# A change to a kernel

A Trainium2 kernel in Tile. Each change is traced through the code before it is run; then its result is given, and at the end why.

## The inputs

From the reference program:

~~~python
D_MODEL = 1024
BATCH = 1
SEQ = 512
DEPTH = 2
CHUNK = 64
Q_BLOCK = 128
N_MIXERS = 2
MEM_LEN = 256
MEM_WIDTH = D_MODEL // 4
MEM_HEADS = 4
MEM_HEAD_DIM = MEM_WIDTH // MEM_HEADS
TOKEN_WIDTH = D_MODEL - MEM_WIDTH
MIX_WIDTH = TOKEN_WIDTH + MEM_WIDTH
DIFF_HEAD_DIM = 64
DIFF_HEADS = TOKEN_WIDTH // (2 * DIFF_HEAD_DIM)
DIFF_PROJ = 3 * TOKEN_WIDTH + MEM_WIDTH
GLA_HEADS = 4
GLA_V_DIM = TOKEN_WIDTH // GLA_HEADS
GLA_K_DIM = GLA_V_DIM // 2
GLA_GATE_RANK = 16
GLA_GATE_TAU = 16.0
GLA_PROJ = 2 * GLA_HEADS * GLA_K_DIM + 2 * TOKEN_WIDTH + GLA_GATE_RANK + MEM_WIDTH
REL_BUCKETS = 32
REL_MAX_DIST = 128
D_FF = ((8 * D_MODEL // 3 + 127) // 128) * 128
CONV_WIDTH = 3
EPS = 1e-6
N_DIFF_LAYERS = (DEPTH + N_MIXERS - 1) // N_MIXERS
N_GLA_LAYERS = DEPTH // N_MIXERS
kernel_name = 'hybrid_diffattn_gla_memxattn_convffn'
_drawn_inputs = setup_inputs
def setup_inputs(seed: int = 0) -> dict:
    key = jax.random.key(seed)
    ks = jax.random.split(key, 21)
    f32 = jnp.float32
    def nrm(k, shape, scale):
        return jax.random.normal(k, shape, f32) * scale
    def gain(k, shape):
        return 1.0 + 0.05 * jax.random.normal(k, shape, f32)
    return {
        'x': nrm(ks[0], (BATCH, SEQ, D_MODEL), 1.0),
        'mem': nrm(ks[1], (BATCH, MEM_LEN, D_MODEL), 1.0),
        'rel_bias': nrm(ks[2], (REL_BUCKETS, DIFF_HEADS), 0.5),
        'attn_norm': gain(ks[3], (DEPTH, D_MODEL)),
        'ffn_norm': gain(ks[4], (DEPTH, D_MODEL)),
        'mem_norm': gain(ks[5], (DEPTH, D_MODEL)),
        'w_in_diff': nrm(ks[6], (N_DIFF_LAYERS, D_MODEL, DIFF_PROJ), D_MODEL ** -0.5),
        'diff_qk_norm': gain(ks[7], (N_DIFF_LAYERS, 2, DIFF_HEAD_DIM)),
        'diff_lambda': nrm(ks[8], (N_DIFF_LAYERS, 4, DIFF_HEAD_DIM), 0.1),
        'diff_out_norm': gain(ks[9], (N_DIFF_LAYERS, 2 * DIFF_HEAD_DIM)),
        'w_in_gla': nrm(ks[10], (N_GLA_LAYERS, D_MODEL, GLA_PROJ), D_MODEL ** -0.5),
        'gla_gate_w': nrm(ks[11], (N_GLA_LAYERS, GLA_GATE_RANK, GLA_HEADS * GLA_K_DIM), GLA_GATE_RANK ** -0.5),
        'gla_gate_b': nrm(ks[12], (N_GLA_LAYERS, GLA_HEADS * GLA_K_DIM), 0.1),
        'gla_out_norm': gain(ks[13], (N_GLA_LAYERS, GLA_V_DIM)),
        'w_mem_kv': nrm(ks[14], (DEPTH, D_MODEL, 2 * MEM_WIDTH), D_MODEL ** -0.5),
        'mem_qk_norm': gain(ks[15], (DEPTH, 2, MEM_HEAD_DIM)),
        'w_out': nrm(ks[16], (DEPTH, MIX_WIDTH, D_MODEL), MIX_WIDTH ** -0.5),
        'w_up': nrm(ks[17], (DEPTH, D_MODEL, 2 * D_FF), D_MODEL ** -0.5),
        'conv_w': nrm(ks[18], (DEPTH, CONV_WIDTH, 2 * D_FF), CONV_WIDTH ** -0.5),
        'conv_b': nrm(ks[19], (DEPTH, 2 * D_FF), 0.02),
        'w_down': nrm(ks[20], (DEPTH, D_FF, D_MODEL), D_FF ** -0.5),
    }
def setup_inputs(seed=0):
    import zlib
    import numpy as np
    out = dict(_drawn_inputs(seed))
    spreads = {}
    factors = {'mem_norm': 8.0,
     'gla_gate_b': 3.493,
     'gla_out_norm': 12.316,
     'mem_qk_norm': 8.0,
     'conv_b': 2.956}
    for name, (base, spread) in spreads.items():
        noise = np.random.default_rng([zlib.crc32(name.encode()), seed]).standard_normal(out[name].shape)
        drawn = base * np.exp(spread * noise) if base else spread * noise
        out[name] = __import__('jax').numpy.asarray(drawn.astype(out[name].dtype))
    for name, factor in factors.items():
        out[name] = (out[name] * factor).astype(out[name].dtype)
    return out
~~~

## The kernel

This version passes the check below. Parts that the changes do not touch are left out, as marked.

~~~python
import math
from bisect import bisect
from collections import deque
from contextlib import ExitStack
from itertools import cycle
import concourse.bass as bass
import concourse.tile as tile
from concourse import mybir
from concourse._compat import with_exitstack
F32 = mybir.dt.float32
F32R = mybir.dt.float32r
I32 = mybir.dt.int32
AF = mybir.ActivationFunctionType
ALU = mybir.AluOpType
AX = mybir.AxisListType
PSUM = bass.MemoryType.PSUM
DRAM = bass.MemoryType.DRAM
D = 1024
S = 512
KT = D // 128
NB = S // 128
MEM = 256
DFF = 2816
NJ = 2 * DFF // 128
EPS = 1e-6
LAM_INIT = 0.8 - 0.6 * math.exp(-0.3 * 0)
WTILE = 1024
HALVES = (4, 4, 3)
XS = 36
WB = 6
TOGETHER = (((0, 2), (0, 0)), ((0, 3),), ((0, 1), (1, 1)), ((1, 2), (1, 0)), ((1, 3),))
NT = 3 * len(TOGETHER)
VNAMES = ('v0', 'v0', 'v2')
SCRIPT = """
# ... lines 35 to 39 left out
    L4 P2 4.55 P3 1.62 V2 T3 2.27 T4
    L5 M6 s0 V3 b1 2.6 V4 1.3 T5 1.3
    L7 M8 3.5 T6 F0 3.64 b0
    V5 T7 8.42 V6 s1 N5 N4 F1
    L9 V7 P4 b2 4.45 T8 T9 s2 3.0
    L10 V8 3.55 X P5 q0
    L11 b3 V9 T10 4.2
# ... lines 47 to 50 left out
ORDER = (('v', 0), ('qk', 1), ('kv', 0), ('qk', 2), ('vm', 2), ('kv', 1))
GLA = ("""
# ... lines 53 to 71 left out
PASS = ([[(0, (0, 1, 2)), (1, (0, 1, 2)), (2, (0, 1, 2)), (3, (0, 1, 2))],
# ... lines 73 to 75 left out
def _pieces():
    plan = []
    def piece(key, name, i, ks, *ranges):
        plan.append((key, name, i, ks, ranges))
    for l in range(2):
# ... lines 81 to 89 left out
                elif key[0] == "vm":
                    p = key[1]
                    piece(key, w, 0, K8, (1536 + 256 * p, 1792 + 256 * p), (2304, 2560))
                else:
                    p = key[1]
                    piece(key, w, 0, K8, (1536 + 256 * p, 2048 + 256 * p))
        else:
            w = "w_in_gla"
            piece(("gm", 1), w, 0, K8, (2304, 2576))
            for c in range(5):
                piece(("g", c), w, 0, K8, (512 * c, min(512 * c + 512, 2304)))
        for i, part in enumerate(PASS[l]):
            for c, ks in part:
                piece(("o", l, i, c), "w_out", l, ks, (256 * c, 256 * c + 256))
        base = 0
        for nq in HALVES:
            for q in range(base, base + nq):
                ks = (6, 7, 4, 5, 0, 1, 2, 3) if q in SEVEN else K8
                piece(("ua", l, q), "w_up", l, ks, (256 * q, 256 * q + 256))
                piece(("ug", l, q), "w_up", l, K8, (DFF + 256 * q, DFF + 256 * q + 256))
            for c in range(4):
                whole = base + nq == sum(HALVES) and (l == 0 or c == 3)
                piece(("dw" if whole else "dn", l, base, c), "w_down", l, tuple(range(2 * base, 2 * base + 2 * nq)),
                      (256 * c, 256 * c + 256))
            base += nq
    return plan
def _blocks():
    out = []
    for key, name, i, ks, ranges in _pieces():
        w = sum(b - a for a, b in ranges)
        step = WTILE // w
        out.append([(name, i, ks[j:j + step], ranges, w) for j in range(0, len(ks), step)])
    return out
SEVEN = ()
SUMS_AT = {}
TURNS = ('mm', 'mm', 'sm', 'sm', 'lg', 'lg', 'tp', 'tp')
class Filler:
    def __init__(self):
        self.q = deque()
        self.credit = 0.0
    def add(self, cost, fn):
        self.q.append((cost, fn))
    def mark(self, name):
        self.q.append((0.0, name))
    def _pop(self):
        cost, fn = self.q.popleft()
        if isinstance(fn, str):
            return fn
        fn()
        self.credit -= cost
        return None
    def fill(self, us):
        self.credit = min(self.credit, 0.0) + us
        while self.q and (self.credit > 0 or isinstance(self.q[0][1], str)):
            self._pop()
    def need(self, name):
        if any(fn == name for _, fn in self.q):
            credit = self.credit
            while self._pop() != name:
                pass
            self.credit = credit
    def flush(self):
        while self.q:
            self._pop()
        self.credit = 0.0
@with_exitstack
def trunk(ctx, tc, head_d, x_t, mem_t, wpack, cols_a_d, cols_d, conv_d, gate_d, rel_bias, diff_lambda, consts, onehot, out):
    nc = tc.nc
    mm = nc.tensor.matmul
    V, A, G = nc.vector, nc.scalar, nc.gpsimd
    perm = ctx.enter_context(tc.tile_pool(name="perm", bufs=1))
    xs = ctx.enter_context(tc.tile_pool(name="xs", bufs=1))
    wp = ctx.enter_context(tc.tile_pool(name="wp", bufs=2))
    cp = ctx.enter_context(tc.tile_pool(name="cp", bufs=4))
    ps = ctx.enter_context(tc.tile_pool(name="ps", bufs=2, space=PSUM))
    dr = ctx.enter_context(tc.tile_pool(name="dr", bufs=1, space=DRAM))
    ctx.enter_context(tc.manual_schedule(engines={mybir.EngineType.PE}))
    def bank(tag):
        return ps.tile([128, 512], F32, name=f"ps_{tag}", tag=tag)
    def xtile():
        return xs.tile([128, S], F32, name="xt", tag="xs", bufs=XS)
    def split_tiles(pool=None, tag="xs", bufs=XS):
        pool = pool or xs
        return (pool.tile([128, S], F32R, name=tag + "h", tag=tag, bufs=bufs),
                pool.tile([128, S], F32R, name=tag + "l", tag=tag, bufs=bufs))
    def small(name, bufs=None):
        return cp.tile([128, 16], F32, name=name, tag=name, bufs=bufs)
    def blk(b, w=128):
        return slice(w * b, w * b + w)
    C = perm.tile([128, 536], F32, name="C")[:, :512]
    ident = C[:, 0:128]
    MP, MF = C[:, 128:256].bitcast(I32), C[:, 256:384].bitcast(I32)
    eps = perm.tile([128, 1], F32, name="eps")
    V.memset(eps, EPS)
    def transpose(dst, src):
        n = src.shape[0]
        nc.tensor.transpose(dst, src, ident[:n, :n])
    def tables(name):
        tc.keep_in_program_order(A.preload_act_table_set(name))
    def newton(v, y, t):
        V.tensor_mul(t, y, y)
        V.scalar_tensor_tensor(t, t, -0.5, v, op0=ALU.mult, op1=ALU.mult)
        V.scalar_tensor_tensor(y, t, 1.5, y, op0=ALU.add, op1=ALU.mult)
    def rsqrt(src, n, inv, on_dve=False, y=None, later=False):
        v, t = small("rs_v")[:, :n], small("rs_t")[:, :n]
        y = small("rs_y")[:, :n] if y is None else y
        V.tensor_scalar(v, src, inv, EPS, op0=ALU.mult, op1=ALU.add)
        if on_dve:
# ... lines 198 to 208 left out
    plan, blocks, made = _pieces(), _blocks(), []
    at = [0]
    def split_weights(c, raw, hi, lo, pin=False):
        ins = A.copy(hi[:, c], raw[:, c])
        if pin:
            tc.keep_in_program_order(ins)
        V.tensor_sub(lo[:, c], raw[:, c], hi[:, c].bitcast(F32))
    def raw_tile():
        return wp.tile([128, WTILE], F32, name="raw", tag="raw", bufs=3)
    def load_raw(raw, n):
        nc.sync.dma_start(raw[:, :n], wpack[at[0], :, :n])
        at[0] += 1
        return raw
    order = [(i, len(b[2]), b[4]) for i, piece in enumerate(blocks) for b in piece]
    first_of = [sum(len(q) for q in blocks[:i]) for i in range(len(blocks) + 1)]
    done, raw_q = [0], deque()
    def ahead():
        while len(raw_q) < 3 and done[0] + len(raw_q) < len(order):
            _, n, w = order[done[0] + len(raw_q)]
            raw_q.append(load_raw(raw_tile(), n * w))
    def combined(raw, n, plain):
        pairs = n // 2
        full = lambda t: t[:, :512 * pairs].rearrange("p (j i c) -> p j i c", j=pairs, i=4)
        (h0, l0), (h1, l1) = [tuple(wp.tile([128, WTILE], F32R, name=t, tag=t, bufs=WB) for t in ("whi", "wlo"))
                              for _ in range(2)]
        r, wsum, js = full(raw), sum_tile(), pairs - plain
        a12, a22, a11, a21 = (r[:, plain:, i] for i in range(4))
        sv = wsum[:, :512 * js].rearrange("p (i j c) -> p i j c", i=4, j=js)
# ... lines 237 to 258 left out
    def by_seven(i):
        key = plan[i][0]
        return key[0] == "dn" or key[0] == "ua" and key[2] in SEVEN
    def sum_tile():
        return sum_pool[0].tile([128, WTILE], F32, name="wsum", bufs=2)
    def make_block(raws=None):
        i, n, w = order[done[0]]
        if raws is None:
            ahead()
            raw = raw_q.popleft()
        else:
            raw = raws.pop(0)
        done[0] += 1
        while len(made) <= i:
            made.append([])
        if by_seven(i):
            made[i] += combined(raw, n, int(plan[i][0][0] == "ua" and not made[i]))
        else:
            hi, lo = (wp.tile([128, WTILE], F32R, name=t, tag=t, bufs=WB) for t in ("whi", "wlo"))
            split_weights(slice(0, n * w), raw, hi, lo, i == 2)
            made[i] += [(hi[:, blk(j, w)], lo[:, blk(j, w)]) for j in range(n)]
        if raws is None:
            ahead()
    used, sum_pool = [0], [None]
    def weights(key, by_block=False):
        i = used[0]
        assert plan[i][0] == key, (plan[i][0], key)
        limit = first_of[i] + WB if by_block else first_of[min(i + 2, len(plan))]
        while done[0] < min(max(limit, first_of[i + 1]), len(order)):
            make_block()
        used[0] += 1
        parts, made[i] = made[i], None
        return parts
    def freed(i, k):
        if k in [sum(len(b[2]) for b in blocks[i][:j + 1]) - 1 for j in range(len(blocks[i]))] and done[0] < len(order):
            make_block()
    def split(hi, lo, src, gain):
        A.activation(hi, src, AF.Copy, scale=gain)
        V.scalar_tensor_tensor(lo, src, gain, hi.bitcast(F32), op0=ALU.mult, op1=ALU.subtract)
    F = Filler()
    def gemm(sh, sl, nb, key, w, evac, hook=None, late=False, spare=False):
        got, open_ = [], {}
        piece = [q[0] for q in plan].index(key)
        def unit(b, k0, k1):
# ... lines 303 to 314 left out
            if k1 == KT:
                if hook is not None and b == 0:
                    hook()
                evac(b, open_.pop(b))
# ... lines 319 to 323 left out
    def product(p, parts, n, pairs, ids=None, total=None):
        ids = range(len(parts)) if ids is None else ids
        total = len(parts) if total is None else total
        first, last = (ids[0], ids[-1]) if len(ids) == total else (0, total - 1)
        for i in ids:
            (hi, lo), (bh, bl) = parts[i], pairs[i]
            mm(p, hi[:, blk(n)], bh, start=i == first, stop=False)
            mm(p, hi[:, blk(n)], bl, start=False, stop=False)
            mm(p, lo[:, blk(n)], bh, start=False, stop=i == last)
    xT = [None] * KT
    xh, xl = [None] * KT, [None] * KT
    xres = dr.tile([KT, 128, S], F32, name="xres")
    bias_d = dr.tile([6, 640], F32, name="bias_d")
    cols_a = perm.tile([128, 32], F32, name="cols_a")
    cols = perm.tile([128, 26], F32, name="cols")
    cv = [perm.tile([128, 4, NJ], F32, name=f"cv{l}") for l in range(2)]
    nlam = perm.tile([128, 1], F32, name="nlam")
    kmT = [None, perm.tile([128, 2, MEM], F32, name="kmT1")]
    vm = [None, perm.tile([128, 2, MEM], F32, name="vm1")]
    r_x = perm.tile([128, 3, 4], F32, name="r_x")
    r_mem = perm.tile([128, 2], F32, name="r_mem")
    def col(i, t=cols):
        return t[:, i:i + 1]
# ... lines 347 to 354 left out
    def group_norm(pool, y, nb, ng, d, on_dve=False, pin=False):
        ss = small("ss")
        for b in range(0, nb, 2):
            sq = xtile()[:, :2 * ng * d]
            A.activation(sq, y[:, b:b + 2].rearrange("p b n -> p (b n)"), AF.Square)
            ins = V.reduce_sum(ss[:, b * ng:(b + 2) * ng], sq.rearrange("p (g d) -> p g d", d=d), axis=AX.X)
            if pin and b == 0:
                tc.keep_in_program_order(ins)
        r = rsqrt(ss[:, :nb * ng], nb * ng, 1.0 / d, on_dve)
        yv = y.rearrange("p b (g d) -> p (b g) d", d=d)
        V.tensor_mul(yv, yv, r.unsqueeze(2).to_broadcast([128, nb * ng, d]))
    def bias_parts(rb, rs):
        V.tensor_copy(rs[:64, :6], rb)
        V.tensor_sub(rs[32:64, :6], rb[32:64], rs[32:64, :6].bitcast(F32))
    def bias_rows(rs, oh):
        out = []
        for tag, c in (("lg", slice(0, 512)), ("tp", slice(512, 640))):
            p = bank(tag)[:, :c.stop - c.start]
            mm(p, rs, oh[:, c], start=True, stop=True)
            out.append(p[:6])
        return out
    def lam(lv, lp):
        l2 = small("l2", 1)[:, :2]
        lv4 = lv.rearrange("p (a c b) -> p a c b", a=2, c=2)
        V.tensor_mul(lp, lv4[:, :, 0], lv4[:, :, 1])
        V.reduce_sum(l2, lp, axis=AX.X)
        A.activation(l2, l2, AF.Exp)
        V.scalar_tensor_tensor(nlam, l2[:, 1:2], -LAM_INIT, l2[:, 0:1], op0=ALU.add, op1=ALU.subtract)
# ... lines 383 to 385 left out
    def squares(src, acc):
        sq = xtile()
        A.activation(sq, src, AF.Square)
        if acc[0] is not None:
            V.tensor_add(sq, sq, acc[0])
        acc[0] = sq
    def token_rsqrt(tag, sq, nb, y, on_dve=False):
        p, ss = bank(tag), small("ss")[:, :nb]
        for b in range(nb):
            transpose(p[:, blk(b)], sq[:, blk(b)])
        V.reduce_sum(ss, p[:, :128 * nb].rearrange("p (b n) -> p b n", b=nb), axis=AX.X)
        return rsqrt(ss, nb, 1.0 / D, on_dve, y=y)
    def small_vectors():
        for c in (c_dq, c_mq(0), c_mq(1)):
            V.tensor_scalar_mul(c, c, 0.125)
        V.tensor_scalar_mul(c_do, c_do, 1.0 - LAM_INIT)
        for t in range(3):
            V.tensor_scalar_mul(c_go(t), c_go(t), 0.5)
        lam(lv, xtile()[:, 0:128].rearrange("p (a b) -> p a b", a=2))
    E = mybir.EngineType
    load = nc.sync.dma_start
    with tc.tile_pool(name="ini", bufs=1) as ip, tc.manual_schedule(engines={E.Activation, E.DVE, E.Pool, E.SP}):
        rb = ip.tile([64, 6], F32, name="rb")
        rs = ip.tile([128, 128], F32R, name="rs")
        oh_raw = ip.tile([64, 640], F32, name="oh_raw")
        oh = ip.tile([128, 640], F32R, name="oh")
# ... lines 412 to 418 left out
        raws = [ip.tile([128, WTILE], F32, name=f"raw{i}") for i in range(4)]
        for t in (blk(0, S // 2), blk(1, S // 2)):
            A.dma_start(raws[0][:, t], wpack[0, :, t])
        head = ip.tile([128, 32 + S], F32, name="head")
# ... lines 423 to 429 left out
        load(cols_a, cols_a_d)
        at[0] = 4
        load(ident, consts[:, 0:128])
        for i in range(2):
# ... lines 434 to 442 left out
        def operands(k):
            if k % 2 == 0:
                split_w[0] = [wp.tile([128, WTILE], F32R, name=n, tag=n, bufs=WB) for n in ("whi", "wlo")]
            c = blk(k % 2, S)
            hi, lo = split_w[0]
            xh[k], xl[k] = split_tiles()
            if k == 0:
                for t in (blk(0, S // 2), blk(1, S // 2)):
                    V.tensor_copy(hi[:, t], raws[0][:, t])
                V.tensor_sub(lo[:, c], raws[0][:, c], hi[:, c].bitcast(F32))
                for t in (blk(0, S // 2), blk(1, S // 2)):
                    split(xh[0][:, t], xl[0][:, t], xT[0][:, t], col(0, head))
            else:
                split(xh[k], xl[k], xT[k], col(k, head))
                split_weights(c, raws[k // 2], hi, lo)
            parts.append((hi[:, c], lo[:, c]))
            squares(xT[k], acc)
        operands(0)
        for k in range(KT):
# ... lines 462 to 479 left out
            terms = (xh[k], hi), (xh[k], lo), (xl[k], hi)
            full, left, right = slice(0, S), blk(0, S // 2), blk(1, S // 2)
            todo = [(b, i, full) for b in range(NB) for i in range(3)]
            if k == 0:
                todo = [(0, 0, left), (1, 0, left), (0, 0, right), (1, 0, right)] + sorted(
                    [u for u in todo if u[:2] not in ((0, 0), (1, 0))], key=lambda u: u[1])
            for b, i, t in todo:
                xp, w = terms[i]
                mm(first[b][:, t], xp[:, blk(b)], w[:, t], start=k == 0 and i == 0 and t is not right,
                   stop=k == KT - 1 and i == 2)
    for c in range(2):
# ... lines 491 to 497 left out
    def mem_squares():
        for i in range(4):
            squares(memT[i], mem_acc)
        sq = mem_acc[0]
        V.tensor_add(sq[:, 0:256], sq[:, 0:256], sq[:, 256:512])
# ... lines 503 to 505 left out
        def operands(ks=range(KT)):
            if l == 0 and km[0] is None:
                mem_squares()
            if km[0] is None:
                km[0] = xtile().rearrange("p (b n) -> p b n", b=2)
            for k in ks:
                if k % 2 == 0:
                    mh, ml = split_tiles()
                c = blk(k % 2, 256)
                hs[k], ls[k] = mh[:, c], ml[:, c]
                split(hs[k], ls[k], memT[k // 2][:, c], c_mem(l, k))
        def ev(b, p):
            A.activation(km[0][:, b], p[:, :256], AF.Copy, scale=r_mem[:, b:b + 1])
            A.activation(vm[l][:, b], p[:, 256:], AF.Copy, scale=r_mem[:, b:b + 1])
        def keys(tag="lg"):
            F.need(f"kv{l}")
            p = bank(tag)
            for hp in range(2):
                for b in range(2):
                    transpose(p[:, 256 * hp + 128 * b:256 * hp + 128 * b + 128], km[0][:, b, blk(hp)])
            A.activation(kmT[l].rearrange("p a b -> p (a b)"), p, AF.Copy, scale=c_mk(l))
# ... lines 527 to 531 left out
        def __init__(self, pool, l, qm, mix, on_dve):
            self.pool, self.l, self.qm, self.mix, self.on_dve = pool, l, qm, mix, on_dve
            self.live = {}
        def norm(self):
            group_norm(self.pool, self.qm, NB, 4, 64, self.on_dve, self.l == 1)
        def queries(self):
            self.qT = [xtile() for _ in range(2)]
            for hp in range(2):
                p = bank("tp")
                for b in range(NB):
                    transpose(p[:, blk(b)], self.qm[:, b, blk(hp)])
                A.activation(self.qT[hp], p, AF.Copy, scale=c_mq(self.l))
        def logits(self, *blocks):
            banks = [(bank(tag), bank(tag)) for _, tag in zip(blocks, ("lg", "sm") if self.l else ("lg", "tp"))]
            for b, pl in zip(blocks, banks):
                for hp in range(2):
                    for j in range(2):
                        hh = blk(j, 64)
                        mm(pl[j][:, blk(hp, 256)], self.qT[hp][hh, blk(b)], kmT[self.l][hh, hp], start=True, stop=True)
            for b, pl in zip(blocks, banks):
                self.softmax(b, pl)
# ... lines 553 to 566 left out
        def turn(self, u, tag="tp"):
            pe = self.live[u]
            pt = bank(tag)
            for t in range(4):
                transpose(pt[:, blk(t)], pe[:, blk(t)])
            pT = xtile()
            (V.tensor_copy if self.l or u % 2 == 0 else A.copy)(pT, pt)
            self.live[u] = pT
# ... lines 575 to 590 left out
    def do(script, doing):
        for what in script.split():
            if what[0].isdigit():
                F.fill(float(what))
            else:
                doing[what[0]](int(what[1:] or 0))
    def diff_layer(pool, mix, acc):
        r = r_x[:, 0]
        qm = pool.tile([128, NB, MEM], F32, name="qm", bufs=1)
        kmT[0] = pool.tile([128, 2, MEM], F32, name="kmT0", bufs=1)
        vm[0] = pool.tile([128, 2, MEM], F32, name="vm0", bufs=1)
        vm1 = pool.tile([128, NB, 256], F32, name="v0", bufs=1)
        vv = pool.tile([128, NB, 512], F32, name="vv", bufs=1)
        vs = [vv[:, :, 0:256], vv[:, :, 256:512], vm1]
        qk = {}
        def halves(d0, d1):
            def ev(b, p):
                A.activation(d0[:, b], p[:, :256], AF.Copy, scale=r[:, b:b + 1])
                A.activation(d1[:, b], p[:, 256:], AF.Copy, scale=r[:, b:b + 1])
            return ev
        def project_qk(pr):
            qk[pr] = (pool.tile([128, NB, 256], F32, name="qs", bufs=1),
                      pool.tile([128, NB, 256], F32, name="ks", bufs=1))
            gemm(xh, xl, NB, ("qk", pr), 512, halves(*qk[pr]))
            F.mark(f"qk{pr}")
        heads, pairs, scales = {}, {}, {}
        def norms(pr, i):
            F.need(f"qk{pr}")
            group_norm(pool, qk[pr][i], NB, 4, 64)
        def prepare(h):
            pr, j = divmod(h, 2)
            t2 = []
            for src, g, nm in zip(qk[pr], (c_dq, c_dk), ("qT", "kT")):
                dst = pool.tile([128, S], F32, name=nm, bufs=3)
# ... lines 625 to 632 left out
        live = {}
        def members(t):
            pr, s = divmod(t, len(TOGETHER))
            out, at = [], 0
            for j, i in TOGETHER[s]:
                out.append((2 * pr + j, i, 4 * j + i, at))
                at += 128 * (i + 1)
            return pr, out, at
        def bias(h):
            bt = heads[h]["bt"] = pool.tile([128, S], F32, name="bt", bufs=2)
            src = bass.AP(tensor=bias_d.tensor, offset=bias_d[h].offset + 1, ap=[[1, 128], [1, 512]])
            nc.sync.dma_start(bt, src)
            G.memset(bt[0:64, 0:64], -1e30)
        def logits(t, tag="lg"):
            pr, group, _ = members(t)
            P = pairs[pr]
# ... lines 649 to 681 left out
        def turn(t):
            _, _, n = members(t)
            pt = bank("tp")
            for c in range(0, n, 128):
                transpose(pt[:, c:c + 128], live[t][:, c:c + 128])
            wT = xtile()
            A.copy(wT[:, :n], pt[:, :n])
            live[t] = wT
        def values(t):
            pr, group, _ = members(t)
            wT = live.pop(t)
            for h, i, _, at in group:
                H = heads[h]
# ... lines 695 to 700 left out
                H["left"] -= 1
                if H["left"] == 0:
                    output(h, pairs[pr]["s2"][:, 0, 4 * H["j"]:4 * H["j"] + NB])
        def output(h, s0):
# ... lines 705 to 711 left out
            def scale():
                close()
                V.tensor_mul(rs, rs, y)
                o = heads[h]["o"] = pool.tile([128, NB, 128], F32, name="o", bufs=2)
                V.tensor_mul(o, po.rearrange("p (b d) -> p b d", d=128),
                                     rs.unsqueeze(2).to_broadcast([128, NB, 128]))
            scales[h] = scale
        def finish(h):
            p = bank("tp")
            for b in range(NB):
                transpose(p[:, blk(b)], heads[h]["o"][:, b])
            mh, ml = split_tiles()
            split(mh, ml, p, c_do)
            mix[h] = (mh, ml)
        qk[0] = (pool.tile([128, NB, 256], F32, name="qs", bufs=1),
                 pool.tile([128, NB, 256], F32, name="ks", bufs=1))
# ... lines 728 to 734 left out
        for key in ORDER:
# ... lines 736 to 739 left out
            elif key[0] == "vm":
                gemm(xh, xl, NB, key, 512, halves(vs[key[1]], qm))
                F.mark(f"v{key[1]}")
            else:
# ... lines 744 to 759 left out
    def gla_layer(pool, mix, acc):
        r = r_x[:, 2]
        qm = pool.tile([128, NB, MEM], F32, name="qm", bufs=1)
        q = pool.tile([128, NB, 384], F32, name="q", bufs=1)
        k = pool.tile([128, NB, 384], F32, name="k", bufs=1)
        v = pool.tile([128, NB, 768], F32, name="gv", bufs=1)
        rr = pool.tile([128, NB, 768], F32, name="rr", bufs=1)
        gl = xtile().rearrange("p (b n) -> p b n", b=NB)
        G.memset(gl, 0.0)
        gl3, gw3 = split_tiles()
        gl3, gw3 = gl3[:96], gw3[:96, :384]
        rq, rh = small("rq", 2), small("rh", 1)
        def scales():
            token_rsqrt("sm", acc[0], NB, r_x[:, 2], True)
            V.tensor_scalar_mul(rq[:, :NB], r, 96.0 ** -0.5)
            V.tensor_scalar_mul(rh[:, :NB], r, 0.5)
        def copy(dst, src, b, sc=r):
            A.activation(dst, src, AF.Copy, scale=sc[:, b:b + 1])
        def ev_gl(b, p):
            copy(gl[:, b, :16], p[:, :16], b)
            copy(qm[:, b], p[:, 16:], b)
        def ev_r(b, p, off, w):
            th = xtile()[:, :w]
            d = rr[:, b, off:off + w]
            A.activation(th, p, AF.Tanh, scale=rh[:, b:b + 1])
            copy(d, p, b)
            V.scalar_tensor_tensor(d, th, 1.0, d, op0=ALU.add, op1=ALU.mult)
        def ev0(b, p):
            copy(q[:, b], p[:, :384], b, rq)
            copy(k[:, b, :128], p[:, 384:], b)
        def ev1(b, p):
            copy(k[:, b, 128:], p[:, :256], b)
            copy(v[:, b, :256], p[:, 256:], b)
# ... lines 793 to 809 left out
        def turn_gate(i):
            p = bank("tp")
            for b in range(NB):
                transpose(p[:, blk(b)], gl[:, b])
            A.copy(gl3[0:16], p[:16])
            A.copy(gl3[64:80], p[:16])
            V.tensor_sub(gl3[32:48], p[:16], gl3[0:16].bitcast(F32))
# ... lines 817 to 820 left out
        def decay_sums(h):
            pz = bank(("lg", "sm")[h % 2])
            mm(pz[:96], gw3[:, blk(h, 96)], gl3, start=True, stop=True)
            t, la = xtile()[:96], xtile()[:96]
            A.activation(t, pz[:96], AF.Abs)
            A.activation(t, t, AF.Exp, scale=-1.0)
            A.activation(t, t, AF.Ln, bias=1.0)
            V.scalar_tensor_tensor(la, pz[:96], 0.0, t, op0=ALU.min, op1=ALU.subtract)
            sums[h] = pool.tile([96, S], F32, name=f"gs{h}", bufs=1)
            V.tensor_tensor_scan(sums[h], keep, la, 0.0, op0=ALU.mult, op1=ALU.add)
# ... lines 831 to 854 left out
        def products(h):
# ... lines 856 to 862 left out
            x = qx[h] = pool.tile([96, NB, 192], F32, name="qx", bufs=2)
# ... lines 864 to 870 left out
        def scores(h):
            pp = bank("lg")
            for b in range(NB):
                mm(pp[:, blk(b)], ke[:, blk(b)], qi[:, blk(b)], start=True, stop=True)
            V.copy_predicated(sv, MF.unsqueeze(1).to_broadcast([128, NB, 128]),
                              pp.rearrange("p (b n) -> p b n", b=NB))
        def past_scores(h, b2):
            pp = bank("lg")
            for b in (2 * b2, 2 * b2 + 1):
                mm(pp[:, blk(b % 2, 192)], ki[:, blk(b)], qx[h][:, b], start=True, stop=True)
            pv = pp[:, :384].rearrange("p (b c n) -> p b c n", b=2, c=3)
            V.copy_predicated(
                sv[:, 2 * b2:2 * b2 + 2].rearrange("p b (c n) -> p b c n", c=2),
                MP.rearrange("p (c n) -> p c n", c=2).unsqueeze(1).to_broadcast([128, 2, 2, 64]), pv[:, :, 0:3:2])
            A.copy(sv[0:64, 2 * b2:2 * b2 + 2, 64:128], pv[0:64, :, 1])
        def turn_keys(h):
            pt = bank("tp")
            for b in range(3):
                transpose(pt[:, blk(b, 96)], ed[:, blk(b)])
            kd[h] = pool.tile([128, 3, 96], F32, name="kd", bufs=1)
            A.copy(kd[h].rearrange("p b d -> p (b d)"), pt[:, :288])
        state = {}
        def states(h, b2):
            if h:
                F.need("v")
            p = bank("lg")
            bs = (0, 1) if b2 == 0 else (2,)
            for b in bs:
                mm(p[:96, blk(b % 2, 192)], kd[h][:, b], v[:, b, blk(h, 192)], start=True, stop=True)
            for b in bs:
                sl = p[:96, blk(b % 2, 192)]
                sn = pool.tile([96, 192], F32, name="st", bufs=4)
# ... lines 903 to 907 left out
        def outputs(h, b2):
            hv = blk(h, 192)
            if b2 == 0:
                o_[h] = pool.tile([128, NB, 192], F32, name="go", bufs=2)
            po = bank("sm")
            for b in (2 * b2, 2 * b2 + 1):
                oc = blk(b % 2, 192)
                mm(po[:, oc], s[:, blk(b)], v[:, b, hv], start=True, stop=b == 0)
                if b:
                    mm(po[:, oc], qx[h][:, b, 0:128], state[b - 1], start=False, stop=True)
            A.copy(o_[h][:, 2 * b2:2 * b2 + 2].rearrange("p b d -> p (b d)"), po[:, :384])
        rn = {}
        def norm(h):
            ss = small("ss")[:, :NB]
            for b in range(0, NB, 2):
                sq = xtile()[:, :384]
                A.activation(sq, o_[h][:, b:b + 2].rearrange("p b n -> p (b n)"), AF.Square)
                V.reduce_sum(ss[:, b:b + 2], sq.rearrange("p (g d) -> p g d", d=192), axis=AX.X)
            rn[h] = rsqrt(ss, NB, 1.0 / 192, True, y=small("rs0")[:, :NB])
        def gate(h):
            F.need(f"r{h // 2}")
            for b in range(NB):
                hv = rr[:, b, blk(h, 192)]
                V.scalar_tensor_tensor(hv, o_[h][:, b], rn[h][:, b:b + 1], hv, op0=ALU.mult, op1=ALU.mult)
        def finish(t):
            p = bank("tp")
            for b in range(NB):
                transpose(p[:, blk(b)], rr[:, b, blk(t)])
            mh, ml = split_tiles()
            split(mh, ml, p, c_go(t % 3))
            mix[t] = (mh, ml)
# ... lines 939 to 945 left out
    def load_x(src):
        for k in range(KT):
            xT[k] = xtile()
            nc.sync.dma_start(xT[k], src[k])
    def update(n, p, gain, acc):
        V.tensor_add(xT[n], xT[n], p)
        if gain is None:
            return
        xh[n], xl[n] = split_tiles()
        split(xh[n], xl[n], xT[n], gain(n))
        squares(xT[n], acc)
    def out_proj(l, mix, part, acc, late=None):
        got, kk = {}, dict(PASS[l][part])
        turns = cycle(("mm", "mm", "sm", "sm") if late is not None else ("mm", "sm") if acc else ("mm",))
        def unit(n, i):
            c, ks = n // 2, kk[n // 2]
            if i == 0:
                if c not in got:
                    got[c] = weights(("o", l, part, c))
                got["p", n] = bank(next(turns))
            p = got["p", n]
            product(p, got[c], n % 2, [mix[k] for k in ks], (i,))
            if i == len(ks) - 1:
                update(n, p, None if acc is None else (lambda k: c_ffn(l, k)), acc)
        def give(units):
            for u in units:
                F.add(0.65, lambda u=u: unit(*u))
        units = [(2 * c + n, i) for c, ks in PASS[l][part] for n in range(2) for i in range(len(ks))]
        if late is None:
            return give(units)
        early = [u for u in units if u[0] < 4 and kk[u[0] // 2][u[1]] != late]
        if l == 0:
            early.sort(key=lambda u: u[1] >= 2)
        give([u for u in early if u[0] < 3])
        return lambda: give([u for u in early if u[0] == 3] + [u for u in units if u not in early])
    gate_raw = [None]
    def ffn(pool, l, acc):
        rB = pool.tile([128, S], F32, name="rB", bufs=1)
# ... lines 984 to 986 left out
        live = done[0] - first_of[used[0]]
        left, right = blk(0, 256), blk(1, 256)
        def take(n):
            nb[0] += n
            return [bank(TURNS[i % 8]) for i in range(nb[0] - n, nb[0])]
        def refill():
            nonlocal live
            while done[0] < min(len(order), first_of[min(used[0] + 2, len(plan))]) and live + sizes[done[0]] <= WB:
                live += sizes[done[0]]
                make_block()
        def begin(key):
            nonlocal live
            assert plan[used[0]][0] == key, (plan[used[0]][0], key)
            used[0] += 1
            refill()
            return used[0] - 1
        def whole_piece(i):
            nonlocal live
            while done[0] < first_of[i + 1]:
                live += sizes[done[0]]
                make_block()
            assert live <= WB
            return made[i]
        def release(i, n, all_of_it=False):
            nonlocal live
            live -= n
            if all_of_it:
                made[i] = None
            refill()
        def ctile():
            return pool.tile([128, S], F32, name="cvo", bufs=6)
        def up(i, n):
            p, = take(1)
            product(p, whole_piece(i), n, tokens)
            if n == 1:
                release(i, 2, True)
            return p
        def up_by_seven(i):
            b, seen = take(4), set()
            where = [(2, left), (0, left), (0, right), (1, left), (3, right), (2, right), (3, left)]
            for m, ks in enumerate(((6, 7), (4, 5), (0, 1), (2, 3))):
                while len(made) <= i or len(made[i]) <= m:
                    refill()
                part = made[i][m]
# ... lines 1031 to 1033 left out
                else:
                    for r in steps:
                        c, h = where[r]
                        (hi, lo), (vh, vl) = part[r], sums_of[ks][r]
                        for t, (w, v) in enumerate(((hi, vh), (hi, vl), (lo, vh))):
                            mm(b[c][:, h], w, v, start=c > 1 and c not in seen, stop=m == 3 and t == 2 and r in (2, 5, 6, 3))
                            seen.add(c)
                if m % 2:
                    release(i, 2, m == 3)
            u, w = ctile(), ctile()
            A.copy(u[:, left], b[2][:, left])
            V.tensor_add(w[:, right], u[:, left], b[2][:, right])
            V.tensor_add(u[:, right], w[:, right], b[3][:, right])
            V.tensor_add(w[:, left], w[:, right], b[3][:, left])
            V.tensor_add(w[:, right], u[:, right], b[3][:, left])
            V.tensor_add(b[0], b[0], u)
            V.tensor_add(b[1], b[1], w)
            return b[:2]
        def conv(p, j):
            V.tensor_mul(p, p, rB)
            c = ctile()
            A.activation(c, p, AF.Identity, scale=cv[l][:, 2, j:j + 1], bias=cv[l][:, 3, j:j + 1])
            V.scalar_tensor_tensor(c[:, 1:], p[:, :S - 1], cv[l][:, 1, j:j + 1], c[:, 1:], op0=ALU.mult, op1=ALU.add)
            V.scalar_tensor_tensor(c[:, 2:], p[:, :S - 2], cv[l][:, 0, j:j + 1], c[:, 2:], op0=ALU.mult, op1=ALU.add)
            return c
        def row_scales(sq):
            p = bank("tp")
            (one, _), (hi, lo) = split_tiles(), split_tiles()
            G.memset(one[:, :128].bitcast(F32), 1.0)
            A.copy(hi, sq)
            V.tensor_sub(lo, sq, hi.bitcast(F32))
            mm(p, one[:, :128], hi, start=True, stop=False)
            mm(p, one[:, :128], lo, start=False, stop=True)
            v, t = xtile(), xtile()
            A.activation(rB, p, AF.Ln, scale=1.0 / D, bias=eps)
            V.tensor_scalar(v, p, 1.0 / D, EPS, op0=ALU.mult, op1=ALU.add)
            A.activation(rB, rB, AF.Exp, scale=-0.5)
            newton(v, rB, t)
        def mid_tile():
            return xs.tile([128, S], F32R, name="mid", tag="xs", bufs=XS)
        def parts_of(t, hi, lo):
            A.copy(hi, t)
            V.tensor_sub(lo, t, hi.bitcast(F32))
        def combine(b2, b1, bh, bl, fh, fl, E, parts):
            t = sum_tile()
            q = [blk(i, 256) for i in range(4)]
            E.tensor_sub(t[:, q[0]], b1[:, right], b1[:, left])
            E.tensor_sub(t[:, q[1]], b2[:, right], t[:, q[0]])
            E.tensor_sub(t[:, q[2]], b2[:, right], b1[:, right])
            E.tensor_sub(t[:, q[3]], b2[:, left], t[:, q[1]])
            parts(t)
            return q
        def operands(h, lo, bh, bl, fh, fl):
            two = lambda hi, lw, c: (hi[:, c], lw[:, c])
            return [(fh, fl), two(bh, bl, left), two(bh, bl, right), (h[3], lo[3]), (h[0], lo[0]), (h[1], lo[1]),
                    (h[2], lo[2])]
        def mid_sums(c2, ops, E):
            h, lo = (pool.tile([128, 2 * S], F32R, name="mid2", bufs=8) for _ in range(2))
            def parts(t):
                for c in ((blk(0, S), blk(1, S)) if E is V else (blk(0, 2 * S),)):
                    parts_of(t[:, c], h[:, c], lo[:, c])
            q = combine(*c2, *ops, E, parts)
            return operands([h[:, c] for c in q], [lo[:, c] for c in q], *ops)
        def scaled(k):
            t = ctile()
            A.activation(t, xT[k], AF.Copy, scale=c_ffn(l, k))
            return t
        def token_sums(ks):
            (bh, bl), (fh, fl) = (tokens[k] for k in ks)
            tiles = [split_tiles() for _ in range(2)]
            def parts(t):
                for i, (hi, lo) in enumerate(tiles):
                    parts_of(t[:, blk(i, S)], hi, lo)
            combine(scaled(ks[0]), scaled(ks[1]), None, None, None, None, G, parts)
            h, lo = ([t[i][:, c] for t in tiles for c in (left, right)] for i in range(2))
            sums_of[ks] = operands(h, lo, bh, bl, fh[:, left], fl[:, left])
        place = [(2, left), (0, left), (0, right), (1, left), (1, right), (2, right), (3, left)]
        steps, close = (1, 2, 0, 5, 4, 6, 3), {2: 0, 5: 2, 6: 3, 3: 1}
        def down(base, nq, mids, pairs, last, acc2):
            first = used[0]
            whole = [plan[first + c][0][0] == "dw" for c in range(4)]
            banks, seen = {}, [set() for _ in range(4)]
            def start(c):
                begin(("dw" if whole[c] else "dn", l, base, c))
                banks[c] = take(2 if whole[c] else 4)
            def emitted(c, m):
                if m == nq - 1 or m % 2:
                    release(first + c, 1 if whole[c] else 2, m == nq - 1)
            def seven(c, m, some=steps):
                while len(made) <= first + c or len(made[first + c]) <= m:
                    refill()
                for i in some:
                    b, h = place[i]
                    (hi, lo), (bh, bl) = made[first + c][m][i], mids[m][i]
                    for t, (w, v) in enumerate(((hi, bh), (hi, bl), (lo, bh))):
                        mm(banks[c][b][:, h], w, v, start=b not in seen[c], stop=m == nq - 1 and t == 2 and i in close)
                        seen[c].add(b)
                if some[-1] != steps[-1]:
                    return
                emitted(c, m)
                if m == nq - 1:
                    decode(c)
            def decode(c):
                b, x1, x2, u, y = banks[c], xT[2 * c], xT[2 * c + 1], ctile(), ctile()[:, left]
                A.copy(u[:, left], b[2][:, left])
                V.tensor_add(x1, x1, b[0])
                V.tensor_add(y, u[:, left], b[2][:, right])
                V.tensor_add(u[:, right], y, b[1][:, right])
                V.tensor_add(y, y, b[3][:, left])
                V.tensor_add(x2, x2, b[1])
                V.tensor_add(x1, x1, u)
# ... lines 1145 to 1149 left out
            def eight(c, n, m0, m1, total=nq):
                parts = whole_piece(first + c)
                product(banks[c][n], parts, n, pairs, range(2 * m0, 2 * m1), 2 * total)
# ... lines 1153 to 1175 left out
            if whole[3]:
# ... lines 1177 to 1181 left out
                V.tensor_add(xT[7], xT[7], banks[3][1])
                for t, p, queue in zip((left, right), take(2), (nc.sync, nc.scalar)):
                    p = p[:, :S // 2]
                    parts = made[first + 3]
# ... lines 1186 to 1188 left out
        base, acc2 = 0, None
        for part, nq in enumerate(HALVES):
            mids, pairs = [], []
            last = part == len(HALVES) - 1
            for q in range(base, base + nq):
                a, c2, ops, ca = begin(("ua", l, q)), [], [], None
                if q in SEVEN:
                    ca = [conv(p, 2 * q + n) for n, p in enumerate(up_by_seven(a))]
                g = None
                for n in range(2):
                    ua = None if ca else up(a, n)
                    if g is None:
                        g = begin(("ug", l, q))
                    ug = up(g, n)
# ... lines 1203 to 1210 left out
                    if n == 0 or last:
                        ops += [mid_tile(), mid_tile()]
                        parts_of(cn, *ops[-2:])
                        pairs.append(ops[-2:])
                    else:
                        m = mid_tile()
                        ops += [m[:, left], m[:, right]]
                        parts_of(cn[:, left], *ops[-2:])
                    if 2 * q + n in SUMS_AT:
                        token_sums(SUMS_AT[2 * q + n])
                if last:
                    ops[2:] = [t[:, left] for t in ops[2:]]
                if not last or l == 1:
                    mids.append(mid_sums(c2, ops, V if end else G))
            acc2 = [None]
            if last and l == 0:
                tables("natural_log_exp_and_others")
                gw = gate_raw[0] = ctile()[:96, :384]
                G.memset(gw, 0.0)
                for b in range(3):
# ... lines 1231 to 1235 left out
    for l in range(2):
        with tc.tile_pool(name=f"at{l}", bufs=2) as pool:
# ... lines 1238 to 1241 left out
            else:
                gla_layer(pool, mix, sums)
                out_proj(1, mix, len(PASS[1]) - 1, acc)
                F.flush()
        with tc.tile_pool(name=f"ff{l}", bufs=2) as pool:
# ... lines 1247 to 1250 left out
    same = (i[:, None] // 64) == (i[None, :] // 64)
# ... lines 1252 to 1262 left out
def kernel(**inputs):
# ... lines 1264 to 1271 left out
    def wide(a, n):
        return a.reshape(n, 128).T
    blocks = [b for piece in _blocks() for b in piece]
    wpack = np.zeros((len(blocks), 128, WTILE), np.float32)
    for i, (name, l, ks, ranges, w) in enumerate(blocks):
        t = f[name][l].reshape(-1, 128, f[name].shape[-1])[list(ks)]
        t = np.concatenate([t[:, :, a:b] for a, b in ranges], axis=-1)
        wpack[i, :, :len(ks) * w] = t.transpose(1, 0, 2).reshape(128, -1)
    go = f["gla_out_norm"][0]
    two = lambda a: np.concatenate([a, a], axis=-1).reshape(-1, 128).T
# ... lines 1282 to 1299 left out
    for name, a in layouts.items():
        a = np.ascontiguousarray(a)
        arrays[f"in_{name}_dram"] = a
        args.append(nc.dram_tensor(f"in_{name}_dram", a.shape, mybir.dt.from_np(a.dtype),
                                   kind="ExternalInput").ap())
    args.append(nc.dram_tensor("out_0_dram", (KT, 128, S), F32, kind="ExternalOutput").ap())
# ... lines 1306 to 1310 left out
~~~

## The check

Each version is built for the chip and then run in the instruction-level simulator with its race detector on. The run must end, and the outputs must be finite and agree with the reference within bounds. A version can fail by a data race, a semaphore race, a deadlock, NaN or inf, wrong values, a read of memory that it has not written, or a refusal by the build. The simulator fills memory that was never written with NaN and refuses most reads of bytes that still belong to an earlier tile. Tile gives a tile its slot at its first write; tiles of one tag take their slots in the order in which the code first writes them, while other ready work may be reordered; a deadlock over slots is found when the kernel is built.

## Change 1, to the kernel above

~~~diff
--- before.py
+++ after.py
@@ -120,8 +120,8 @@
         step = WTILE // w
         out.append([(name, i, ks[j:j + step], ranges, w) for j in range(0, len(ks), step)])
     return out
-SEVEN = ()
-SUMS_AT = {}
+SEVEN = (4,5,6,7,8,9)
+SUMS_AT = {5:(4,5),6:(0,1),7:(2,3)}
 TURNS = ('mm', 'mm', 'sm', 'sm', 'lg', 'lg', 'tp', 'tp')
 class Filler:
     def __init__(self):
@@ -1075,12 +1075,13 @@
             A.copy(hi, t)
             V.tensor_sub(lo, t, hi.bitcast(F32))
         def combine(b2, b1, bh, bl, fh, fl, E, parts):
-            t = sum_tile()
+            t = [ctile(), ctile()] if E is V else [sum_tile()]
             q = [blk(i, 256) for i in range(4)]
-            E.tensor_sub(t[:, q[0]], b1[:, right], b1[:, left])
-            E.tensor_sub(t[:, q[1]], b2[:, right], t[:, q[0]])
-            E.tensor_sub(t[:, q[2]], b2[:, right], b1[:, right])
-            E.tensor_sub(t[:, q[3]], b2[:, left], t[:, q[1]])
+            at = lambda i: t[i // 2][:, q[i % 2]] if E is V else t[0][:, q[i]]
+            E.tensor_sub(at(0), b1[:, right], b1[:, left])
+            E.tensor_sub(at(1), b2[:, right], at(0))
+            E.tensor_sub(at(2), b2[:, right], b1[:, right])
+            E.tensor_sub(at(3), b2[:, left], at(1))
             parts(t)
             return q
         def operands(h, lo, bh, bl, fh, fl):
@@ -1090,8 +1091,9 @@
         def mid_sums(c2, ops, E):
             h, lo = (pool.tile([128, 2 * S], F32R, name="mid2", bufs=8) for _ in range(2))
             def parts(t):
-                for c in ((blk(0, S), blk(1, S)) if E is V else (blk(0, 2 * S),)):
-                    parts_of(t[:, c], h[:, c], lo[:, c])
+                for i, x in enumerate(t):
+                    c = blk(i, 2 * S // len(t))
+                    parts_of(x, h[:, c], lo[:, c])
             q = combine(*c2, *ops, E, parts)
             return operands([h[:, c] for c in q], [lo[:, c] for c in q], *ops)
         def scaled(k):
@@ -1100,10 +1102,10 @@
             return t
         def token_sums(ks):
             (bh, bl), (fh, fl) = (tokens[k] for k in ks)
-            tiles = [split_tiles() for _ in range(2)]
+            tiles = [split_tiles(pool, "vs", 12) for _ in range(2)]
             def parts(t):
                 for i, (hi, lo) in enumerate(tiles):
-                    parts_of(t[:, blk(i, S)], hi, lo)
+                    parts_of(t[0][:, blk(i, S)], hi, lo)
             combine(scaled(ks[0]), scaled(ks[1]), None, None, None, None, G, parts)
             h, lo = ([t[i][:, c] for t in tiles for c in (left, right)] for i in range(2))
             sums_of[ks] = operands(h, lo, bh, bl, fh[:, left], fl[:, left])
~~~

### Trace

1. The hunks in order.
- `SEVEN = (4,5,6,7,8,9)` and `SUMS_AT = {5:(4,5),6:(0,1),7:(2,3)}`: the k order of six `ua` pieces per layer, `by_seven`, the `up_by_seven` branch (four PSUM banks per call), three `token_sums` calls per layer.
- `combine`: on V, `t` becomes two `ctile()` (tag `cvo`, 6 slots of 2048 B). On G it is one `sum_tile()` (tag `wsum`, 2 slots of 4096 B). The indices go through `at(i)`.
- `mid_sums`: `parts` walks the list, in widths of 512 or 1024.
- `token_sums`: four tiles per call go from tag `xs` (36 slots) to tag `vs` in the ffn pool, `bufs` 12; it reads `t[0]`.

2. Are the sums ready before they are read? `if 2 * q + n in SUMS_AT` fires at q=2 n=1 with (4,5), q=3 n=0 with (0,1) and q=3 n=1 with (2,3). The first reader is `up_by_seven` at q=4, where m=1,2,3 uses (4,5), (0,1), (2,3). For m=0, (6,7), `combined` is given `plain` = 1 because `made[i]` is empty, and the plain branch is in lines left out. Each of the three sums is written before q=4.

3. Does the k order agree with the operands? In `_pieces` a SEVEN piece uses `(6, 7, 4, 5, 0, 1, 2, 3)`, so each pair is (ks[0], ks[1]). `combined` views 512 columns as four 128-column parts in the order a12, a22, a11, a21, so ks[0] meets the second block row of tokens. `combine(scaled(ks[0]), scaled(ks[1]), ...)` has signature `(b2, b1, ...)`. The plain operands are `bh,bl = tokens[ks[0]]` and `fh = tokens[ks[1]]`. They match.

4. Does the seven-product decode close algebraically? The products go P1 to b2 left, P2 to b0 left, P3 to b0 right, P4 to b1 left, P5 to b3 right, P6 to b2 right, P7 to b3 left. The adds give u.left=P1, w.right=P1+P6, u.right=P1+P6+P5, w.left=P1+P6+P7, then w.right=P1+P6+P5+P7. `b[0] += u` yields P1+P2 and P1+P6+P5+P3. `b[1] += w` yields P4+P1+P6+P7 and P1+P6+P5+P7. The fourth sum is `b2 left - at(1)`, a sign flip that makes every decode step an addition. These are Winograd's four outputs.

5. Do the start flags harm a bank? Banks 2 and 3 start on their first product, at m=1. By the Trainium skill's PSUM page a starting matmul clears the bits of the whole bank, so the other half's first matmul overwrites. Only one start happens per bank. Banks 0 and 1 use `c>1` to skip the start, so their start lies in the left-out plain lines. Each V add has one PSUM input and 4-byte data, which is legal.

6. `combine` on V: at(0), at(1) are t[0] columns 0:256 and 256:512; at(2), at(3) are the same ranges of t[1]. Each is written before it is read: at(0) before at(1), at(1) before at(3). `parts` then uses `blk(i, 512)`, so h columns 0:512 take t[0] and 512:1024 take t[1]. On G, `len(t)` is 1, the width is 1024, and `at(3)` is columns 768:1024. In `token_sums`, always G, `t[0][:, blk(i, S)]` covers both halves. The local name `at` hides the outer list only inside `combine`. Indexing is consistent.

7. Can `cvo` with six slots lock? At q=2, n=1, at most four conv tiles plus two `scaled` tiles are live: six. At q=7, u, w, c0, c1 and two gate tiles make six; t0 and t1 then reuse slots of u and w, whose last readers are the adds into b[0], b[1]. `mid_sums` on V has two c2 tiles and two t tiles. Every wait points to an earlier reader, so no printed line closes a cycle. How lines 1203 to 1210 use tiles is not shown.

8. Can the weight counter stall? A SEVEN `ua` piece has two blocks, and `combined` takes two pairs of tiles for each. `up_by_seven` releases 2 after m=1 and 2 after m=3, and `ug` follows with 2. The most is 4+2=6=WB. Blocks are made in plan order, so the `ua` being waited on precedes everything else. If `sizes`, left out, counts 2 for these blocks, `refill` always makes progress.

9. Lifetime of the `xs` tiles: xT has 8, `tokens` 16, and `mid_tile` 3 per q for q=0..3, that is 12. 8+16+12=36=XS, so that tag has no room for token sums that live through q=9. Under `vs`, 3 calls of 4 tiles make exactly 12, all live through q=9, and no thirteenth is asked for in a layer. Slots close; bytes remain.

10. SBUF bytes per partition while the ffn pool is open.
- `perm`: C 2144, cv 1408, kmT1 2048, vm1 2048, and the columns and small tiles near 420, about 8070.
- `xs`: 36 × 2048 = 73728.
- `wp`: whi 24576, wlo 24576, raw 3 × 4096 = 12288, total 61440.
- `cp`: rs_v, rs_t, rs_y, ss, rs0 at 256 each = 1280, l2 64, rq 128, rh 64, total 1536 from printed names.
- ffn pool: rB 2048, cvo 12288, mid2 8 × 4096 = 32768, wsum 8192, total 55296.
Before the change this is about 200070.

11. The change adds `vs` 12 × 2048 = 24576, giving about 224646 bytes, or 219.4 KiB. Nothing shrinks: `wsum` keeps two buffers, `cvo` six. The `wsum` pool is the ffn pool if `sum_pool[0]` is set there (left out).

12. Which limit applies? The Trainium skill's SBUF page gives 224 KiB active per partition (229376) and about 208 KiB (212992) usable once the 16 KiB DMA-descriptor scratch is reserved. Against 212992 the new total is over by about 11650 bytes; the old one was under by about 12900. If the scratch were not reserved it would fit, with about 4730 bytes left.

13. Does the passing code contradict 208 KiB? The GLA pool's printed tiles: qm 4096, q 6144, k 6144, gv 12288, rr 12288, gs0 to gs3 8192, qx 6144, st 3072, go 6144, kd 1152, total 65664. With perm, xs, wp and cp (144774) this is 210438 bytes, under 212992 by about 2550. The printed tiles do not refute the limit. Hidden pool tiles there could, and `kernel`, which might set the scratch, is partly left out.

14. Weighing. The algebra, indices, write order and slot counts hold in the printed lines. The serious finding is space: `tiles = [split_tiles(pool, "vs", 12) for _ in range(2)]` raises the ffn pool by 24 KiB where the documented usable size leaves about 12.6 KiB. It would be met at the build, before any execution, on every schedule. The doubt is whether the scratch is reserved in this build. The forecast is a refusal for lack of SBUF space, with a pass as the main alternative.

Verdict before the run: the build refuses it (chance of passing: 42 in 100).

### Result

The version passed the check.

## Why change 1 passed

A near version deadlocked:

~~~text
DeadlockException: Deadlock detected!
Tile xsl_3176 (needed by I-3189, InstTensorTensor from kernel.py::1076) is waiting for a slot of tag 'xs' of pool 'xs' (bufs=36); all of that tag's slots are held by mid_2764, mid_2765, mid_2842, mid_2928, mid_2929, mid_3006, mid_3092, mid_3093, mid_3170, xsh_2496, xsh_2506, xsh_2517, xsh_2528, xsh_2564, xsh_2588, xsh_2624, xsh_2648, xsh_3173, xsh_3175, xsl_2497, xsl_2507, xsl_2518, xsl_2529, xsl_2565, xsl_2589, xsl_2625, xsl_2649, xsl_3174, xt_1738, xt_1740, xt_1742, xt_1744, xt_1746, xt_1748, xt_1750, xt_1752.
[cut]
~~~

From that version to this one:

~~~diff
--- before.py
+++ after.py
@@ -1076,10 +1076,11 @@
             V.tensor_sub(lo, t, hi.bitcast(F32))
         def combine(b2, b1, bh, bl, fh, fl, E, parts):
-            t = sum_tile()
+            t = [ctile(), ctile()] if E is V else [sum_tile()]
             q = [blk(i, 256) for i in range(4)]
-            E.tensor_sub(t[:, q[0]], b1[:, right], b1[:, left])
-            E.tensor_sub(t[:, q[1]], b2[:, right], t[:, q[0]])
-            E.tensor_sub(t[:, q[2]], b2[:, right], b1[:, right])
-            E.tensor_sub(t[:, q[3]], b2[:, left], t[:, q[1]])
+            at = lambda i: t[i // 2][:, q[i % 2]] if E is V else t[0][:, q[i]]
+            E.tensor_sub(at(0), b1[:, right], b1[:, left])
+            E.tensor_sub(at(1), b2[:, right], at(0))
+            E.tensor_sub(at(2), b2[:, right], b1[:, right])
+            E.tensor_sub(at(3), b2[:, left], at(1))
             parts(t)
             return q
@@ -1091,6 +1092,7 @@
             h, lo = (pool.tile([128, 2 * S], F32R, name="mid2", bufs=8) for _ in range(2))
             def parts(t):
-                for c in ((blk(0, S), blk(1, S)) if E is V else (blk(0, 2 * S),)):
-                    parts_of(t[:, c], h[:, c], lo[:, c])
+                for i, x in enumerate(t):
+                    c = blk(i, 2 * S // len(t))
+                    parts_of(x, h[:, c], lo[:, c])
             q = combine(*c2, *ops, E, parts)
             return operands([h[:, c] for c in q], [lo[:, c] for c in q], *ops)
@@ -1101,8 +1103,8 @@
         def token_sums(ks):
             (bh, bl), (fh, fl) = (tokens[k] for k in ks)
-            tiles = [split_tiles() for _ in range(2)]
+            tiles = [split_tiles(pool, "vs", 12) for _ in range(2)]
             def parts(t):
                 for i, (hi, lo) in enumerate(tiles):
-                    parts_of(t[:, blk(i, S)], hi, lo)
+                    parts_of(t[0][:, blk(i, S)], hi, lo)
             combine(scaled(ks[0]), scaled(ks[1]), None, None, None, None, G, parts)
             h, lo = ([t[i][:, c] for t in tiles for c in (left, right)] for i in range(2))
~~~

The easiest place to break was tag `xs`, with `XS = 36` slots. Through `up` and `down`, `xT` holds 8 and `tokens` 16. `mid_tile` adds 3 per q while `last` is false: two at n=0, one at n=1.

The near version's message shows the table full at q=2, n=1. It lists 8 `xt`, 8 older `xsh` and 8 older `xsl`, 9 `mid`, and `xsh_3173`, `xsl_3174`, `xsh_3175`: 36. The fourth tile of the first `token_sums`, `xsl_3176`, has no slot, because 33 + 4 = 37. That rule (36 slots, all held) is in the message; the holders' lifetimes come from the code, since `sums_of` is read from q=4 and tokens through q=10.

`tiles = [split_tiles(pool, "vs", 12) for _ in range(2)]` takes the sums off `xs`. Three calls of four tiles fill exactly 12 slots, and `xs` ends part 0 at 8 + 16 + 12 = 36. In the last part four mids for each of three q again make 12.

The `combine` and `mid_sums` edits are not named by the message; whether they were also needed is not run. Space held too: the build accepted roughly 224646 printed bytes. The pass settles nothing about the chip.

The trace in hindsight. Step 12 went wrong: "Against 212992 the new total is over by about 11650 bytes". It took the 16 KiB DMA-descriptor scratch as reserved in this build without checking. The sum itself recounts to about 224646, which is 4730 under the 229376 active bytes; the accepted build disagrees with 212992 as this kernel's limit, likely because less than 16 KiB of scratch is reserved.

The printed code does not settle it: `kernel`, which might set the scratch, is partly left out.

Step 13 asked whether passing code contradicts the limit, found only 2550 bytes of slack and still let the limit decide. Step 14 then ranked space above the slot result. Step 9 was right: it found the 36 and the 12 that decide the near version. The suspected second fault, space, is absent from the passing version.

To carry over. When long-lived tiles move to a tag of their own, count the holders of the old tag and the new one at the fullest trip. Before charging the 16 KiB descriptor scratch against SBUF, check whether `kernel` sets the scratch to another size.
